# A change to a kernel

A Trainium2 kernel in Tile for eight cores. Each change is traced through the code before it is run; then its result is given, and at the end why.

## The reference

~~~python
import jax, jax.numpy as jnp
from jax import lax
import numpy as np
D_MODEL = 2048
BATCH = 1
SEQ = 512
DEPTH = 1
CHUNK = 64
Q_BLOCK = 128
SB_HEADS = 8
SB_HEAD_DIM = 128
SB_WIDTH = SB_HEADS * SB_HEAD_DIM
SGU_GROUPS = 8
SGU_GROUP_DIM = 128
SGU_WIDTH = SGU_GROUPS * SGU_GROUP_DIM
SGU_LEN = 128
D_FF = 4 * D_MODEL
IN_COLS = 3 * SB_WIDTH + 2 * SGU_WIDTH + 2 * D_MODEL
EPS = 1e-6
kernel_name = "hybrid_stickbreak_sgu_block"
def rms_norm(x, g):
    xf = x.astype(jnp.float32)
    y = xf * lax.rsqrt(jnp.mean(xf * xf, axis=-1, keepdims=True) + EPS)
    return (y * g.astype(jnp.float32)).astype(x.dtype)
def layer_norm(x, g, b):
    xf = x.astype(jnp.float32)
    mu = jnp.mean(xf, axis=-1, keepdims=True)
    xc = xf - mu
    y = xc * lax.rsqrt(jnp.mean(xc * xc, axis=-1, keepdims=True) + EPS)
    return (y * g.astype(jnp.float32) + b.astype(jnp.float32)).astype(x.dtype)
def stick_breaking_attention(q, k, v):
    seq = q.shape[2]
    scale = SB_HEAD_DIM ** -0.5
    outs = []
    for blk in range(seq // Q_BLOCK):
        q0 = blk * Q_BLOCK
        kend = q0 + Q_BLOCK
        qb = q[:, :, q0:kend].astype(jnp.float32)
        kb = k[:, :, :kend].astype(jnp.float32)
        vb = v[:, :, :kend]
        z = jnp.einsum('bhtd,bhsd->bhts', qb, kb) * scale
        t_idx = q0 + jnp.arange(Q_BLOCK)[:, None]
        s_idx = jnp.arange(kend)[None, :]
        past = s_idx < t_idx
        log_keep = jnp.where(past, jax.nn.log_sigmoid(-z), 0.0)
        tail = lax.cumsum(log_keep, axis=3, reverse=True) - log_keep
        log_a = jax.nn.log_sigmoid(z) + tail
        a = jnp.where(past, jnp.exp(log_a), 0.0)
        outs.append(jnp.einsum('bhts,bhsd->bhtd', a.astype(v.dtype), vb))
    return jnp.concatenate(outs, axis=2)
def spatial_gating(u, v, ln_g, ln_b, w_s, b_s):
    bsz, seq, _ = v.shape
    v = layer_norm(v, ln_g, ln_b)
    vc = v.reshape(bsz, seq // SGU_LEN, SGU_LEN, SGU_GROUPS, SGU_GROUP_DIM)
    pos = jnp.arange(SGU_LEN)
    mask = (pos[None, :] // CHUNK) <= (pos[:, None] // CHUNK)
    w = jnp.where(mask[None], w_s, jnp.zeros_like(w_s))
    mixed = jnp.einsum('gij,bcjgd->bcigd', w, vc) + b_s.T[:, :, None]
    return u * mixed.reshape(bsz, seq, SGU_WIDTH)
def setup_float32(seed: int = 0) -> dict:
    key = jax.random.key(0)
    ks = jax.random.split(key, 16)
    f32 = jnp.float32
    nrm = lambda k, shape, s: jax.random.normal(k, shape, f32) * s
    return {
        "x": nrm(ks[0], (BATCH, SEQ, D_MODEL), 1.0),
        "g_mix": 1.0 + nrm(ks[1], (DEPTH, D_MODEL), 0.05),
        "w_in": nrm(ks[2], (DEPTH, D_MODEL, IN_COLS), D_MODEL ** -0.5),
        "g_q": 1.0 + nrm(ks[3], (DEPTH, SB_HEADS, SB_HEAD_DIM), 0.05),
        "g_k": 1.0 + nrm(ks[4], (DEPTH, SB_HEADS, SB_HEAD_DIM), 0.05),
        "sgu_ln_g": 1.0 + nrm(ks[5], (DEPTH, SGU_WIDTH), 0.05),
        "sgu_ln_b": nrm(ks[6], (DEPTH, SGU_WIDTH), 0.02),
        "w_spatial": nrm(ks[7], (DEPTH, SGU_GROUPS, SGU_LEN, SGU_LEN), SGU_LEN ** -0.5),
        "b_spatial": 1.0 + nrm(ks[8], (DEPTH, SGU_GROUPS, SGU_LEN), 0.05),
        "w_oa": nrm(ks[9], (DEPTH, SB_WIDTH, D_MODEL), SB_WIDTH ** -0.5),
        "w_ob": nrm(ks[10], (DEPTH, SGU_WIDTH, D_MODEL), SGU_WIDTH ** -0.5),
        "w_out": nrm(ks[11], (DEPTH, D_MODEL, D_MODEL), D_MODEL ** -0.5),
        "g_ff": 1.0 + nrm(ks[12], (DEPTH, D_MODEL), 0.05),
        "w_ff1": nrm(ks[13], (DEPTH, D_MODEL, D_FF), D_MODEL ** -0.5),
        "w_ff2": nrm(ks[14], (DEPTH, D_FF, D_MODEL), D_FF ** -0.5),
    }
def reference_float32(x, g_mix, w_in, g_q, g_k, sgu_ln_g, sgu_ln_b, w_spatial, b_spatial,
              w_oa, w_ob, w_out, g_ff, w_ff1, w_ff2):
    bsz, seq, _ = x.shape
    splits = [SB_WIDTH, 2 * SB_WIDTH, 3 * SB_WIDTH,
              3 * SB_WIDTH + SGU_WIDTH, 3 * SB_WIDTH + 2 * SGU_WIDTH,
              3 * SB_WIDTH + 2 * SGU_WIDTH + D_MODEL]
    for l in range(DEPTH):
        h = rms_norm(x, g_mix[l])
        proj = h @ w_in[l]
        q, k, v_sb, u, v_sg, gate_a, gate_b = jnp.split(proj, splits, axis=-1)
        q = rms_norm(q.reshape(bsz, seq, SB_HEADS, SB_HEAD_DIM), g_q[l])
        k = rms_norm(k.reshape(bsz, seq, SB_HEADS, SB_HEAD_DIM), g_k[l])
        v_sb = v_sb.reshape(bsz, seq, SB_HEADS, SB_HEAD_DIM)
        o = stick_breaking_attention(q.transpose(0, 2, 1, 3), k.transpose(0, 2, 1, 3),
                                     v_sb.transpose(0, 2, 1, 3))
        y_a = o.transpose(0, 2, 1, 3).reshape(bsz, seq, SB_WIDTH) @ w_oa[l]
        u = jax.nn.gelu(u, approximate=False)
        v_sg = jax.nn.gelu(v_sg, approximate=False)
        s = spatial_gating(u, v_sg, sgu_ln_g[l], sgu_ln_b[l], w_spatial[l], b_spatial[l])
        y_b = s @ w_ob[l]
        merged = jax.nn.sigmoid(gate_a) * y_a + jax.nn.sigmoid(gate_b) * y_b
        x = x + merged @ w_out[l]
        h2 = rms_norm(x, g_ff[l])
        x = x + jnp.square(jax.nn.relu(h2 @ w_ff1[l])) @ w_ff2[l]
    return x
_drawn_inputs = setup_float32
def setup_float32(seed=0):
    import zlib
    import numpy as np
    out = dict(_drawn_inputs(seed))
    spreads = {}
    factors = {'g_q': 7.947, 'g_k': 7.617, 'sgu_ln_g': 3.799, 'sgu_ln_b': 8.0, 'b_spatial': 3.626}
    for name, (base, spread) in spreads.items():
        noise = np.random.default_rng([zlib.crc32(name.encode()), seed]).standard_normal(out[name].shape)
        drawn = base * np.exp(spread * noise) if base else spread * noise
        out[name] = __import__('jax').numpy.asarray(drawn.astype(out[name].dtype))
    for name, factor in factors.items():
        out[name] = (out[name] * factor).astype(out[name].dtype)
    return out
def setup_inputs():
    return {k: jnp.asarray(v).astype(jnp.bfloat16) for k, v in setup_float32(0).items()}
def reference(**inputs):
    out = reference_float32(**{k: v.astype(jnp.float32) for k, v in inputs.items()})
    return jax.tree.map(lambda v: v.astype(jnp.bfloat16), out)
~~~

## The kernel

This version passes the check below.

~~~python
import concourse.bass as bass
from concourse import mybir
BF = mybir.dt.bfloat16
F32 = mybir.dt.float32
ALU = mybir.AluOpType
ACT = mybir.ActivationFunctionType
CORES = ("core_a", "core_b", "hbm")
GROUPS = [list(range(8))]
EPS = 1e-6
NEG = -30000.0
def input_shard_spec():
    return {
        "x": (None, None, CORES),
        "g_mix": (None, CORES),
        "g_q": (None, CORES, None),
        "g_k": (None, CORES, None),
        "sgu_ln_g": (None, CORES),
        "sgu_ln_b": (None, CORES),
        "w_spatial": (None, CORES, None, None),
        "b_spatial": (None, CORES, None),
        "w_oa": (None, None, CORES),
        "w_ob": (None, None, CORES),
        "w_out": (None, None, CORES),
        "g_ff": (None, CORES),
        "w_ff1": (None, None, CORES),
        "w_ff2": (None, None, CORES),
    }
def kernel(tc, ins, outs):
    nc = tc.nc
    PE, V, S, G, SP = nc.tensor, nc.vector, nc.scalar, nc.gpsimd, nc.sync
    out = outs[0]
    x = ins["x"]
    ET = mybir.EngineType
    DEP = mybir.DependencyInfo(mybir.DependencyClass.Sync, mybir.DependencyReason.DATA)
    with (
        tc.sbuf_pool(name="const", bufs=1) as cp,
        tc.sbuf_pool(name="acts", bufs=1) as ap_,
        tc.sbuf_pool(name="tmp", bufs=4) as tp,
        tc.psum_pool(name="mm", bufs=4) as mmp,
        tc.psum_pool(name="zz", bufs=2) as zzp,
        tc.psum_pool(name="sm", bufs=2) as smp,
        tc.manual_schedule(engines={ET.PE, ET.Activation, ET.DVE, ET.SP}),
    ):
        last = {}
        T = {}
        waiting = []
        def defer(n, fn):
            waiting.append([n, fn])
        def MM(*a, **k):
            last["pe"] = PE.matmul(*a, **k)
            for w in waiting:
                w[0] -= 1
            while waiting and waiting[0][0] <= 0:
                waiting.pop(0)[1]()
        def TR(*a):
            last["pe"] = PE.transpose(*a)
        def mm(dt=F32, shape=None):
            return mmp.tile(shape or [128, 512], dt, name="mm", tag="mm")
        def sm(shape, dt=F32):
            return smp.tile(shape, dt, name="sm", tag="sm")
        def A(i, shape, name):
            return ap_.tile(shape, BF, name=name, tag=f"A{i}")
        xo = ap_.tile([128, 4, 256], BF, name="xo")
        S.dma_start(out=xo[:], in_=x[0].rearrange("(t p) c -> p t c", p=128))
        pid = SP.partition_id()
        w_in = ins["w_in"]
        sp_loads = []
        def load_win(tile, c0, col, n):
            for kh in range(2):
                d = SP.dma_start(
                    out=tile[:, kh * 8:(kh + 1) * 8, c0:c0 + n],
                    in_=w_in[0, kh * 1024:(kh + 1) * 1024, bass.ds(pid * n + col, n)].rearrange("(k p) c -> p k c", p=128),
                )
                sp_loads.append(d)
        stag = cp.tile([128, 128], BF, name="stag")
        stag2 = cp.tile([128, 128], BF, name="stag2")
        zer = cp.tile([128, 512], BF, name="zer")
        V.memset(stag[:], 0.0)
        V.memset(zer[:], 0.0)
        S.dma_start(out=stag[0:2, :], in_=ins["g_mix"][0, :].rearrange("(k p) -> k p", p=128))
        S.preload_act_table_set("gelu_and_others")
        onesf = cp.tile([128, 128], F32, name="onesf")
        V.memset(onesf[:], 1.0)
        identf = cp.tile([128, 128], F32, name="identf")
        G.affine_select(out=identf[:], in_=onesf[:], compare_op=ALU.is_equal, fill=0.0, base=0, pattern=[[-1, 128]], channel_multiplier=1)
        ident = cp.tile([128, 128], BF, name="ident")
        V.tensor_copy(ident[:], identf[:])
        mhalf = cp.tile([128, 4], F32, name="mhalf")
        V.memset(mhalf[:], -0.5)
        V.memset(stag2[:], 0.0)
        w_ga = A(4, [128, 16, 256], "w_ga")
        w_vv = A(5, [128, 16, 256], "w_vv")
        w_qk = A(6, [128, 16, 256], "w_qk")
        w_gb = A(7, [128, 16, 256], "w_gb")
        w_u = ap_.tile([128, 16, 128], BF, name="w_u", tag="G0")
        load_win(w_ga, 0, 5120, 256)
        def load_rest(behind):
            first = len(sp_loads)
            load_win(w_qk, 0, 0, 128)
            load_win(w_qk, 128, 1024, 128)
            load_win(w_vv, 0, 2048, 128)
            load_win(w_vv, 128, 4096, 128)
            load_win(w_u, 0, 3072, 128)
            load_win(w_gb, 0, 7168, 256)
            tc.add_manual_dep(sp_loads[first].ins, behind.ins.name, DEP, reason="the x exchange goes first")
        wsp = cp.tile([128, 128], BF, name="wsp")
        rows = cp.tile([1, 1, 128], BF, name="rows")
        def load_small():
            G.dma_start(out=stag2[0:1, :], in_=ins["g_q"][0, :, :])
            G.dma_start(out=stag2[1:2, :], in_=ins["g_k"][0, :, :])
            G.dma_start(out=stag2[2:3, :], in_=ins["sgu_ln_g"][:, :])
            G.dma_start(out=stag2[3:5, :], in_=ins["g_ff"][0, :].rearrange("(k p) -> k p", p=128))
            G.dma_start(out=wsp[:], in_=ins["w_spatial"][0, 0, :, :])
            G.dma_start(out=stag2[5:6, :], in_=ins["sgu_ln_b"][:, :])
            G.dma_start(out=rows[:, 0, :], in_=ins["b_spatial"][0, :, :])
        w_ab = ap_.tile([128, 2, 8, 256], BF, name="w_ab", tag="w_ab")
        w_ob, w_oa = w_ab[:, 0], w_ab[:, 1]
        w1 = [ap_.tile([128, 16, 256], BF, name=f"w1_{i}") for i in range(4)]
        w2 = [ap_.tile([128, 8, 2, 256], BF, name="w2_0")]
        queue = []
        def later(dst, src):
            queue.append((dst, src))
        def halves(tile, src, n):
            r = src.rearrange("(k p) c -> p k c", p=128)
            for kh in range(2):
                later(tile[:, kh * n:(kh + 1) * n, :], r[:, kh * n:(kh + 1) * n, :])
        later(w_ob, ins["w_ob"][0].rearrange("(k p) c -> p k c", p=128))
        later(w_oa, ins["w_oa"][0].rearrange("(k p) c -> p k c", p=128))
        def later_wo():
            T["w_o"] = ap_.tile([128, 16, 256], BF, name="w_o", tag="w_o")
            r_ = ins["w_out"][0].rearrange("(k p) c -> p k c", p=128)
            for kh in (1, 0):
                queue.insert(2, (T["w_o"][:, kh * 8:(kh + 1) * 8, :], r_[:, kh * 8:(kh + 1) * 8, :]))
        for i in range(4):
            halves(w1[i], ins["w_ff1"][0, :, i * 256:(i + 1) * 256], 8)
        def later_w2(i):
            for j in range(2):
                later(w2[i][:, :, j, :], ins["w_ff2"][0].rearrange("(r f j p) c -> p f j r c", r=8, f=4, j=2, p=128)[:, i, j])
        def pace(n=1):
            for _ in range(n):
                if queue:
                    dst, src = queue.pop(0)
                    d = SP.dma_start(out=dst, in_=src)
                    tc.add_manual_dep(d.ins, last["pe"].ins.name, DEP, reason="pace the weight loads")
        pc = cp.tile([128, 2], F32, name="pc")
        pc2 = cp.tile([128, 8], F32, name="pc2")
        gq = cp.tile([128, 1], F32, name="gq")
        trif = cp.tile([128, 128], F32, name="trif")
        tri = cp.tile([128, 128], BF, name="tri")
        mneg = cp.tile([128, 128], BF, name="mneg")
        nones = cp.tile([128, 128], BF, name="nones")
        epsc = cp.tile([128, 1], F32, name="epsc")
        nident = cp.tile([128, 128], BF, name="nident")
        onesm = cp.tile([128, 128], BF, name="onesm")
        gk, lng, gff, nlnb = pc2[:, 1:2], pc2[:, 2:3], pc2[:, 3:5], pc2[:, 6:7]
        G.affine_select(out=trif[:], in_=onesf[:], compare_op=ALU.is_ge, fill=0.0, base=0, pattern=[[-1, 128]], channel_multiplier=1)
        def warmup(warm, n):
            for _ in range(n):
                PE.matmul(warm[:], zer[:, 0:128], zer[:], start=True, stop=True)
        def first_consts():
            ps = sm([128, 128], BF)
            TR(ps[:], stag[:], ident[:])
            V.tensor_copy(pc[:], ps[:, 0:2])
        def more_consts():
            V.tensor_scalar(tri[:], trif[:], -1.0, None, ALU.mult)
            V.tensor_scalar(mneg[:], trif[:], NEG, None, ALU.mult)
            V.memset(epsc[:], EPS)
            V.memset(onesm[:], 1.0 / 128.0)
        cur = {}
        def open_group(outs_, n):
            cur["cm"] = tc.collective(replica_groups=GROUPS, shared_outs=outs_, sems=n)
            cur["cc"] = cur["cm"].__enter__()
            cur["i"] = 0
        def close_group():
            cur["cm"].__exit__(None, None, None)
        def allgather(dst, src):
            cc, i = cur["cc"], cur["i"]
            cur["i"] += 1
            cc.remote_dma_broadcast_einops(dst, src, remote_sem=cc.sems[i], repeat="R p f -> S p R f")
            cc.wait_inc(cc.sems[i], 16, acquire=[dst])
        xT = [A(2, [128, 2, 8, 2, 128], "xT0"), A(3, [128, 8, 2, 2, 128], "xT1")]
        x_snd = ap_.tile([128, 4, 2, 128], BF, name="x_snd", tag="xsnd")
        ssq = cp.tile([128, 4], F32, name="ssq")
        ssq_all = cp.tile([128, 8, 4], F32, name="ssq_all")
        r = cp.tile([128, 4], F32, name="r")
        rT = cp.tile([128, 512], F32, name="rT")
        def xk(h, k):
            return xT[0][:, :, k // 2, k % 2, :] if h == 0 else xT[1][:, k // 2, :, k % 2, :]
        def xkt(tb, k):
            return xT[0][:, tb, k // 2, k % 2, :] if tb < 2 else xT[1][:, k // 2, tb - 2, k % 2, :]
        def prep(tb):
            pt = mm(BF, [128, 2, 128])
            for m in range(2):
                TR(pt[:, m, :], xo[:, tb, m * 128:(m + 1) * 128], ident[:])
            d = V.tensor_tensor(x_snd[:, tb], pt[:], pc[:].unsqueeze(2).to_broadcast([128, 2, 128]), ALU.mult)
            if tb < 2:
                allgather(xT[0][:, tb].rearrange("p r m t -> p r (m t)"), x_snd[:, tb].rearrange("p m t -> p (m t)"))
            elif tb == 3:
                allgather(xT[1][:].rearrange("p r b m t -> p r (b m t)"), x_snd[:, 2:4].rearrange("p b m t -> p (b m t)"))
            jk = tp.tile([128, 256], BF, name="jk0", tag="jk", bufs=2)
            S.activation(jk[:], xo[:, tb, :], ACT.Square, accum_out=ssq[:, tb:tb + 1])
            return d
        def stat():
            V.tensor_reduce(r[:], ssq_all[:].rearrange("p r t -> p t r"), mybir.AxisListType.X, ALU.add)
            V.tensor_scalar(r[:], r[:], 1.0 / 2048.0, EPS, ALU.mult, ALU.add)
            G.tensor_tensor(r[:], r[:], mhalf[:], ALU.pow)
        rd = [cp.tile([128, 2, 128], BF, name=f"rd{h}") for h in range(2)]
        def rdiag(h):
            for b in range(2):
                rc = r[:, 2 * h + b:2 * h + b + 1]
                V.tensor_scalar(rd[h][:, b], nident[:], rc, None, ALU.mult)
        def rbc(h):
            ps = sm([128, 256])
            MM(ps[:], nones[:], rd[h][:].rearrange("p a b -> p (a b)"), start=True, stop=True)
            V.tensor_copy(rT[:, hs(h)], ps[:])
        def hs(h):
            return slice(h * 256, h * 256 + 256)
        def rTb(h):
            return rT[:, hs(h)].unsqueeze(1).to_broadcast([128, 2, 256])
        def proj(ps, w, h, m):
            for k in range(16):
                MM(ps, w[:, k, m * 128:(m + 1) * 128], xk(h, k), start=(k == 0), stop=(k == 15))
        tga = ap_.tile([128, 2, 2, 256], F32, name="tga")
        tgb = ap_.tile([128, 2, 2, 256], F32, name="tgb")
        def gate_evac(ps, tg, h):
            V.tensor_tensor(tg[:, h], ps[:], rTb(h), ALU.mult)
        def gate_tanh(tg, h):
            S.activation(tg[:, h], tg[:, h], ACT.Tanh, scale=0.5)
        v_sb = ap_.tile([128, 4, 128], BF, name="v_sb")
        vg = ap_.tile([128, 4, 128], F32, name="vg")
        st = cp.tile([128, 4, 2], F32, name="st")
        def vv(tb):
            ps = mm(F32, [128, 256])
            for k in range(16):
                MM(ps[:], xkt(tb, k), w_vv[:, k, :], start=(k == 0), stop=(k == 15))
            S.mul(vg[:, tb, :], ps[:, 128:256], r[:, tb:tb + 1])
            V.tensor_scalar(v_sb[:, tb, :], ps[:, 0:128], r[:, tb:tb + 1], None, ALU.mult)
        def vgelu():
            for tb in range(4):
                S.activation(vg[:, tb, :], vg[:, tb, :], ACT.Gelu, accum_out=st[:, tb, 0:1])
                jk = tp.tile([128, 128], F32, name="jk", tag="jk", bufs=2)
                V.scalar_tensor_tensor(jk[:], vg[:, tb, :], 1.0, vg[:, tb, :], ALU.mult, ALU.mult, accum_out=st[:, tb, 1:2])
        st_all = cp.tile([128, 8, 8], F32, name="st_all")
        tot = cp.tile([128, 8], F32, name="tot")
        mom = cp.tile([128, 4], F32, name="mom")
        rstd = cp.tile([128, 4], F32, name="rstd")
        vn = ap_.tile([128, 4, 128], BF, name="vn")
        def ln_exchange():
            allgather(st_all[:], st[:].rearrange("p a b -> p (a b)"))
        def ln_stats():
            V.tensor_reduce(tot[:], st_all[:].rearrange("p r a -> p a r"), mybir.AxisListType.X, ALU.add)
            V.scalar_tensor_tensor(rstd[:], tot[:, 0:8:2], 1.0 / 1048576.0, tot[:, 0:8:2], ALU.mult, ALU.mult)
            V.scalar_tensor_tensor(rstd[:], tot[:, 1:8:2], 1.0 / 1024.0, rstd[:], ALU.mult, ALU.subtract)
            V.tensor_scalar(rstd[:], rstd[:], 0.0, EPS, ALU.max, ALU.add)
            G.tensor_tensor(rstd[:], rstd[:], mhalf[:], ALU.pow)
            V.tensor_scalar(mom[:], tot[:, 0:8:2], 1.0 / 1024.0, None, ALU.mult)
        def ln_apply():
            for tb in range(4):
                V.tensor_scalar(vn[:, tb, :], vg[:, tb, :], mom[:, tb:tb + 1], rstd[:, tb:tb + 1], ALU.subtract, ALU.mult)
        wT = cp.tile([128, 128], BF, name="wT")
        bias2 = cp.tile([128, 128], F32, name="bias2")
        def spatial_consts():
            ps = sm([128, 128], BF)
            TR(ps[:], stag2[:], ident[:])
            V.tensor_copy(pc2[:], ps[:, 0:8])
            V.tensor_scalar(gq[:], pc2[:, 0:1], 128.0 ** -0.5, None, ALU.mult)
            V.tensor_scalar(nlnb, pc2[:, 5:6], -1.0, None, ALU.mult)
        def spatial_consts1():
            ps = sm([128, 128], BF)
            TR(ps[:], wsp[:], ident[:])
            V.tensor_copy(wT[:], ps[:])
            V.memset(wT[64:128, 0:64], 0.0)
        nrow = cp.tile([128, 128], F32, name="nrow")
        def spatial_consts2():
            ps = sm([128, 2, 128])
            MM(ps[:, 0], nones[:], wT[:], start=True, stop=True)
            MM(ps[:, 1], nones[0:1, :], rows[:, 0, :], start=True, stop=True)
            V.tensor_scalar(nrow[:], ps[:, 1], -1.0, None, ALU.mult)
            V.scalar_tensor_tensor(bias2[:], ps[:, 0], nlnb, nrow[:], ALU.mult, ALU.add)
        qn = ap_.tile([128, 512], BF, name="qn")
        kn = ap_.tile([128, 512], BF, name="kn")
        qs = [None, None]
        sq = [None, None]
        facs = [None, None]
        def qk_evac(h, ps):
            qs[h] = tp.tile([128, 2, 256], F32, name="qs", tag="f2")
            V.tensor_tensor(qs[h][:], ps[:], rTb(h), ALU.mult)
            sq[h] = tp.tile([128, 512], BF, name="sq", tag="b1", bufs=6)
            S.activation(sq[h][:], qs[h][:].rearrange("p a b -> p (a b)"), ACT.Square)
        def qk_norm(h):
            ms = sm([128, 512])
            MM(ms[:], onesm[:], sq[h][:], start=True, stop=True)
            fac = facs[h] = tp.tile([128, 2, 256], F32, name="fac", tag="f2")
            facf = fac[:].rearrange("p a b -> p (a b)")
            S.activation(facf, ms[:], ACT.Ln, bias=epsc[:, 0:1])
            S.activation(facf, facf, ACT.Exp, scale=-0.5)
        def qk_scale(h):
            fac = facs[h]
            V.scalar_tensor_tensor(qn[:, hs(h)], qs[h][:, 0, :], gq[:, 0:1], fac[:, 0, :], ALU.mult, ALU.mult)
            V.scalar_tensor_tensor(kn[:, hs(h)], qs[h][:, 1, :], gk, fac[:, 1, :], ALU.mult, ALU.mult)
        ug = ap_.tile([128, 512], F32, name="ug")
        def uproj(h):
            ps = mm(F32, [128, 256])
            proj(ps[:], w_u, h, 0)
            V.tensor_tensor(ug[:, hs(h)], ps[:], rT[:, hs(h)], ALU.mult)
        def ugelu():
            S.activation(ug[:], ug[:], ACT.Gelu)
        o_snd = ap_.tile([128, 2, 256], BF, name="o_snd")
        s_snd = ap_.tile([128, 512], BF, name="s_snd")
        def sgu():
            ps = sm([128, 4, 128])
            for b in range(4):
                MM(ps[:, b, :], vn[:, b, :], wT[:], start=True, stop=True)
            t1 = tp.tile([128, 4, 128], F32, name="t1", tag="f2")
            V.scalar_tensor_tensor(t1[:], ps[:], lng, bias2[:].unsqueeze(1).to_broadcast([128, 4, 128]), ALU.mult, ALU.add)
            for h in range(2):
                V.tensor_tensor(s_snd[:, hs(h)], t1[:, 2 * h:2 * h + 2].rearrange("p a b -> p (a b)"), ug[:, hs(h)], ALU.mult)
            for h in range(2):
                allgather(T["s_all"][:, h], s_snd[:, hs(h)])
        class Att:
            def __init__(self, h):
                self.h, self.nb = h, 2 * h + 2
                self.width = [512] * h + [384]
                self.hi, self.at, self.z, self.m, self.sp = [], [], [], [], []
                self.cols = []
                for sb in range(self.nb):
                    t0 = 128 if sb == self.nb - 1 else 0
                    self.cols.append((sb // 2, (sb % 2) * 256, 256 - t0, t0))
            def scores(self, p):
                h = self.h
                if h == 0:
                    zt = mm()
                else:
                    zt = zzp.tile([128, 512], F32, name="zz", tag="zz")
                self.z.append(zt)
                for sb in (2 * p, 2 * p + 1):
                    _, c0, n, t0 = self.cols[sb]
                    first = sb % 2 == 0
                    diag = sb >= 2 * h
                    MM(zt[:, c0:c0 + n], kn[:, sb * 128:(sb + 1) * 128], qn[:, h * 256 + t0:h * 256 + 256], start=first, stop=not diag, skip_group_check=True)
                    if diag:
                        MM(zt[:, c0:c0 + 128], ident[:], mneg[:], start=False, stop=True, skip_group_check=True)
            def soft_a(self, p):
                w, z = self.width[p], self.z[p]
                m = tp.tile([128, 512], F32, name="att_m", tag="f2")
                V.tensor_scalar(m[:, 0:w], z[:, 0:w], 30.0, None, ALU.min)
                S.activation(m[:, 0:w], m[:, 0:w], ACT.Exp)
                S.activation(m[:, 0:w], m[:, 0:w], ACT.Ln, bias=1.0)
                self.m.append(m)
            def soft_b(self, p):
                w, z, m = self.width[p], self.z[p], self.m[p]
                sp = tp.tile([128, 512], F32, name="att_sp", tag="f2")
                V.tensor_tensor(sp[:, 0:w], m[:, 0:w], z[:, 0:w], ALU.max)
                a = tp.tile([128, 512], BF, name="att_hi", tag="b1", bufs=6)
                V.tensor_copy(a[:, 0:w], sp[:, 0:w])
                self.hi.append(a)
                self.sp.append(sp)
            def soft_c(self, p):
                w = self.width[p]
                V.tensor_tensor(self.m[p][:, 0:w], self.sp[p][:, 0:w], self.hi[p][:, 0:w], ALU.subtract)
            def tails(self):
                nb, cols = self.nb, self.cols
                for sb in range(nb - 1, -1, -1):
                    p, c0, n, t0 = cols[sb]
                    zt = self.z[p]
                    MM(zt[:, c0:c0 + n], tri[:], self.hi[p][:, c0:c0 + n], start=False, stop=sb == nb - 1, skip_group_check=True)
                    for s2 in range(sb + 1, nb):
                        p2, c2, n2, t2 = cols[s2]
                        d = t2 - t0
                        MM(zt[:, c0 + d:c0 + d + n2], nones[:], self.hi[p2][:, c2:c2 + n2], start=False, stop=s2 == nb - 1, skip_group_check=True)
                    if sb % 2 == 0:
                        w = self.width[p]
                        a = tp.tile([128, 512], BF, name="att_a", tag="at", bufs=2)
                        m = self.m[p]
                        V.tensor_tensor(m[:, 0:w], zt[:, 0:w], m[:, 0:w], ALU.subtract)
                        S.activation(a[:, 0:w], m[:, 0:w], ACT.Exp)
                        self.at.insert(0, a)
            def values(self):
                h = self.h
                po = sm([128, 256])
                for sb, (p, c0, n, t0) in enumerate(self.cols):
                    MM(po[:, t0:256], v_sb[:, sb, :], self.at[p][:, c0:c0 + n], start=(sb == 0), stop=(sb == self.nb - 1))
                V.tensor_copy(o_snd[:, h, :], po[:])
                allgather(T["o_all"][:, h], o_snd[:, h, :])
        m_snd = ap_.tile([128, 2, 2, 256], BF, name="m_snd")
        m_all = [None, None]
        def merge_a(h):
            pa = mm(F32, [128, 2, 256])
            for m in range(2):
                for k in range(8):
                    MM(pa[:, m, :], w_oa[:, k, m * 128:(m + 1) * 128], T["o_all"][:, h, k, :], start=(k == 0), stop=(k == 7))
            V.scalar_tensor_tensor(tga[:, h], tga[:, h], 1.0, pa[:], ALU.add, ALU.mult)
        def merge_b(h):
            for m in range(2):
                pb = mm(F32, [128, 256])
                for k in range(8):
                    MM(pb[:], w_ob[:, k, m * 128:(m + 1) * 128], T["s_all"][:, h, k, :], start=(k == 0), stop=(k == 7))
                tb_ = tp.tile([128, 256], F32, name="mb", tag="f1", bufs=2)
                V.scalar_tensor_tensor(tb_[:], tgb[:, h, m, :], 1.0, pb[:], ALU.add, ALU.mult)
                V.tensor_tensor(m_snd[:, h, m, :], tb_[:], tga[:, h, m, :], ALU.add)
                allgather(m_all[h][:, m], m_snd[:, h, m, :])
        xn = ap_.tile([128, 4, 256], BF, name="xn")
        g_all = [None, None]
        sx = cp.tile([128, 4], F32, name="sx")
        sx_all = cp.tile([128, 8, 4], F32, name="sx_all")
        rr2 = cp.tile([128, 4], F32, name="rr2")
        def wout(h):
            def send(b):
                tb = 2 * h + b
                pt = sm([128, 2, 128], BF)
                for m in range(2):
                    TR(pt[:, m, :], xn[:, tb, m * 128:(m + 1) * 128], ident[:])
                V.tensor_tensor(T["g_snd"][:, tb], pt[:], gff.unsqueeze(2).to_broadcast([128, 2, 128]), ALU.mult)
                allgather(g_all[h][:, b], T["g_snd"][:, tb].rearrange("p a b -> p (a b)"))
                if tb == 3:
                    allgather(sx_all[:], sx[:])
                    close_group()
            for b in range(2):
                tb = 2 * h + b
                ps = mm(F32, [128, 256])
                n = 0
                for m in range(2):
                    for rk in range(8):
                        MM(ps[:], m_all[h][:, m, rk, b * 128:(b + 1) * 128], T["w_o"][:, rk * 2 + m, :], start=(n == 0), stop=(n == 15))
                        n += 1
                V.scalar_tensor_tensor(xn[:, tb, :], ps[:], 0.5, xo[:, tb, :], ALU.mult, ALU.add)
                jk = tp.tile([128, 256], BF, name="jk2", tag="jk", bufs=2)
                S.activation(jk[:], xn[:, tb, :], ACT.Square, accum_out=sx[:, tb:tb + 1])
                defer(8, lambda b=b: send(b))
        def ff_scale():
            V.tensor_reduce(rr2[:], sx_all[:].rearrange("p r t -> p t r"), mybir.AxisListType.X, ALU.add)
            V.tensor_scalar(rr2[:], rr2[:], 1.0 / 2048.0, EPS, ALU.mult, ALU.add)
            V.reciprocal(rr2[:], rr2[:])
        act_tag = [[2, 3, 4, 5], [6, 7, 0, 1]]
        act_all = [None, None]
        def ff1(h):
            for fp in range(4):
                ps = mm(F32, [128, 2, 2, 128])
                for j in range(2):
                    for k in range(16):
                        MM(ps[:, j], w1[fp][:, k, j * 128:(j + 1) * 128],
                           g_all[h][:, :, k // 2, (k % 2) * 128:(k % 2) * 128 + 128], start=(k == 0), stop=(k == 15))
                if h == 0 and fp == 0:
                    for hh in range(2):
                        act_all[hh] = [A(act_tag[hh][f], [128, 8, 512], f"act{hh}{f}") for f in range(4)]
                    open_group([a[:] for hh in range(2) for a in act_all[hh]], 8)
                a = tp.tile([128, 512], BF, name="ft", tag="ft", bufs=3)
                pf = ps[:].rearrange("p a b c -> p (a b c)")
                rl = tp.tile([128, 512], F32, name="rl", tag="f2")
                S.activation(rl[:], pf, ACT.Relu)
                V.tensor_tensor(a[:], rl[:], pf, ALU.mult)
                allgather(act_all[h][fp][:], a[:])
                yield fp
        y_snd = ap_.tile([128, 4, 256], BF, name="y_snd")
        def ff2(tb):
            h, b = tb // 2, tb % 2
            if tb == 0:
                for hh in range(2):
                    full[hh] = ap_.tile([128, 2, 2048], BF, name=f"full{hh}", tag=("G0", "o_all")[hh])
                open_group([f[:] for f in full], 8)
            f = full[h][:, b, :].rearrange("p (r c) -> p r c", r=8)
            o = out[0, tb * 128:(tb + 1) * 128, :].rearrange("p (r c) -> p r c", r=8)
            for c0, c1 in (((0, 256),) if tb < 3 else ((0, 64), (64, 128), (128, 192), (192, 224), (224, 256))):
                ps = mm(F32, [128, c1 - c0])
                n = 0
                for fp in range(4):
                    for rk in range(8):
                        for j in range(2):
                            MM(ps[:], act_all[h][fp][:, rk, j * 256 + b * 128:j * 256 + b * 128 + 128], w2[fp][:, rk, j, c0:c1], start=(n == 0), stop=(n == 63))
                            n += 1
                V.scalar_tensor_tensor(y_snd[:, tb, c0:c1], ps[:], rr2[:, tb:tb + 1], xn[:, tb, c0:c1], ALU.mult, ALU.add)
                for p0, p1 in ((0, 128),):
                    allgather(f[p0:p1, :, c0:c1], y_snd[p0:p1, tb, c0:c1])
                    SP.dma_start(out=o[p0:p1, :, c0:c1], in_=f[p0:p1, :, c0:c1])
        full = [None, None]
        T["o_all"] = ap_.tile([128, 2, 8, 256], BF, name="o_all", tag="o_all")
        T["s_all"] = ap_.tile([128, 2, 8, 256], BF, name="s_all", tag="s_all")
        open_group([xT[0][:], xT[1][:], ssq_all[:]], 4)
        first_consts()
        for tb in range(4):
            d = prep(tb)
        allgather(ssq_all[:], ssq[:])
        close_group()
        load_rest(d)
        load_small()
        warmup(zzp.tile([128, 512], F32, name="warm", tag="zz"), 7)
        V.memset(nones[:], -1.0)
        V.tensor_scalar(nident[:], identf[:], -1.0, None, ALU.mult)
        more_consts()
        stat()
        rdiag(0)
        rdiag(1)
        pg = [mm(F32, [128, 2, 256]) for _ in range(2)]
        for tb in range(4):
            h, b = tb // 2, tb % 2
            for m in range(2):
                for k in range(16):
                    MM(pg[h][:, m, b * 128:(b + 1) * 128], w_ga[:, k, m * 128:(m + 1) * 128], xkt(tb, k), start=(k == 0), stop=(k == 15))
        def evac(h):
            rbc(h)
            gate_evac(pg[h], tga, h)
            gate_tanh(tga, h)
        ps = mm(F32, [128, 2, 256])
        ps2 = mm(F32, [128, 2, 256])
        defer(4, lambda: evac(0))
        defer(12, lambda: evac(1))
        proj(ps[:, 0, :], w_qk, 0, 0)
        proj(ps2[:, 0, :], w_qk, 1, 0)
        S.preload_act_table_set("natural_log_exp_and_others")
        for h in range(2):
            m_all[h] = A(h, [128, 2, 8, 256], f"m_all{h}")
        open_group([T["o_all"][:], T["s_all"][:], st_all[:], m_all[0][:], m_all[1][:]], 9)
        defer(4, spatial_consts)
        defer(10, spatial_consts1)
        proj(ps[:, 1, :], w_qk, 0, 1)
        qk_evac(0, ps)
        defer(12, lambda: qk_norm(0))
        spatial_consts2()
        later_wo()
        proj(ps2[:, 1, :], w_qk, 1, 1)
        pace(2)
        qk_evac(1, ps2)
        qk_scale(0)
        att = [Att(0), Att(1)]
        defer(12, lambda: qk_norm(1))
        vv(0)
        pace(2)
        qk_scale(1)
        att[0].scores(0)
        att[0].soft_a(0)
        att[0].soft_b(0)
        vv(1)
        pace(2)
        att[1].scores(0)
        att[1].soft_a(0)
        att[0].soft_c(0)
        att[1].scores(1)
        att[1].soft_a(1)
        def mid():
            att[0].tails()
            att[1].soft_b(0)
            att[1].soft_b(1)
            att[1].soft_c(1)
            att[1].soft_c(0)
        defer(16, mid)
        vv(2)
        pace(2)
        defer(26, att[0].values)
        vv(3)
        defer(16, att[1].tails)
        uproj(0)
        S.preload_act_table_set("gelu_and_others")
        vgelu()
        ln_exchange()
        uproj(1)
        ugelu()
        defer(10, att[1].values)
        ps = mm(F32, [128, 2, 256])
        proj(ps[:, 0, :], w_gb, 0, 0)
        ln_stats()
        proj(ps[:, 1, :], w_gb, 0, 1)
        pace(2)
        gate_evac(ps, tgb, 0)
        gate_tanh(tgb, 0)
        ln_apply()
        ps = mm(F32, [128, 2, 256])
        defer(20, sgu)
        proj(ps[:, 0, :], w_gb, 1, 0)
        proj(ps[:, 1, :], w_gb, 1, 1)
        gate_evac(ps, tgb, 1)
        gate_tanh(tgb, 1)
        pace(1)
        merge_a(0)
        merge_b(0)
        pace(1)
        merge_a(1)
        for h in range(2):
            g_all[h] = ap_.tile([128, 2, 8, 256], BF, name=f"g_all{h}", tag=("G0", "o_all")[h])
        merge_b(1)
        close_group()
        open_group([g_all[0][:], g_all[1][:], sx_all[:]], 5)
        T["g_snd"] = ap_.tile([128, 4, 2, 128], BF, name="g_snd", tag="xsnd")
        wout(0)
        wout(1)
        w2.append(ap_.tile([128, 8, 2, 256], BF, name="w2_1", tag="w_ab"))
        w2.append(ap_.tile([128, 8, 2, 256], BF, name="w2_2", tag="s_all"))
        w2.append(ap_.tile([128, 8, 2, 256], BF, name="w2_3", tag="w_o"))
        for i in range(4):
            later_w2(i)
        for h in range(2):
            for fp in ff1(h):
                if h == 0:
                    pace(2)
        close_group()
        assert not queue, len(queue)
        ff_scale()
        for tb in range(4):
            ff2(tb)
        close_group()
~~~

## The check

Each version is built for the chip and then run in the instruction-level simulator with its race detector on. The run must end, and the outputs must be finite and agree with the reference within bounds. A version can fail by a data race, a semaphore race, a deadlock, NaN or inf, wrong values, a read of memory that it has not written, or a refusal by the build. The simulator fills memory that was never written with NaN and refuses most reads of bytes that still belong to an earlier tile. Tile gives a tile its slot at its first write; tiles of one tag take their slots in the order in which the code first writes them, while other ready work may be reordered; a deadlock over slots is found when the kernel is built.

## Change 1, to the kernel above

~~~diff
--- before.py
+++ after.py
@@ -61,7 +61,9 @@
         def A(i, shape, name):
             return ap_.tile(shape, BF, name=name, tag=f"A{i}")
         xo = ap_.tile([128, 4, 256], BF, name="xo")
-        S.dma_start(out=xo[:], in_=x[0].rearrange("(t p) c -> p t c", p=128))
+        xr = x[0].rearrange("(t p) c -> p t c", p=128)
+        S.dma_start(out=xo[:, 0:1], in_=xr[:, 0:1])
+        S.dma_start(out=xo[:, 1:4], in_=xr[:, 1:4])
         pid = SP.partition_id()
         w_in = ins["w_in"]
         sp_loads = []
@@ -72,19 +74,18 @@
                     in_=w_in[0, kh * 1024:(kh + 1) * 1024, bass.ds(pid * n + col, n)].rearrange("(k p) c -> p k c", p=128),
                 )
                 sp_loads.append(d)
-        stag = cp.tile([128, 128], BF, name="stag")
+        pc = cp.tile([128, 2], BF, name="pc")
+        S.dma_start(out=pc[:], in_=ins["g_mix"][0, :].rearrange("(k p) -> p k", p=128))
+        S.preload_act_table_set("gelu_and_others")
         stag2 = cp.tile([128, 128], BF, name="stag2")
         zer = cp.tile([128, 512], BF, name="zer")
-        V.memset(stag[:], 0.0)
-        V.memset(zer[:], 0.0)
-        S.dma_start(out=stag[0:2, :], in_=ins["g_mix"][0, :].rearrange("(k p) -> k p", p=128))
-        S.preload_act_table_set("gelu_and_others")
         onesf = cp.tile([128, 128], F32, name="onesf")
         V.memset(onesf[:], 1.0)
+        V.memset(zer[:], 0.0)
         identf = cp.tile([128, 128], F32, name="identf")
         G.affine_select(out=identf[:], in_=onesf[:], compare_op=ALU.is_equal, fill=0.0, base=0, pattern=[[-1, 128]], channel_multiplier=1)
         ident = cp.tile([128, 128], BF, name="ident")
-        V.tensor_copy(ident[:], identf[:])
+        id_op = V.tensor_copy(ident[:], identf[:])
         mhalf = cp.tile([128, 4], F32, name="mhalf")
         V.memset(mhalf[:], -0.5)
         V.memset(stag2[:], 0.0)
@@ -93,8 +94,14 @@
         w_qk = A(6, [128, 16, 256], "w_qk")
         w_gb = A(7, [128, 16, 256], "w_gb")
         w_u = ap_.tile([128, 16, 128], BF, name="w_u", tag="G0")
-        load_win(w_ga, 0, 5120, 256)
-        def load_rest(behind):
+        def load_ga(k0, k1):
+            return SP.dma_start(
+                out=w_ga[:, k0:k1, :],
+                in_=w_in[0, k0 * 128:k1 * 128, bass.ds(pid * 256 + 5120, 256)].rearrange("(k p) c -> p k c", p=128),
+            )
+        load_ga(0, 8)
+        load_ga(8, 12)
+        def load_rest():
             first = len(sp_loads)
             load_win(w_qk, 0, 0, 128)
             load_win(w_qk, 128, 1024, 128)
@@ -102,7 +109,7 @@
             load_win(w_vv, 128, 4096, 128)
             load_win(w_u, 0, 3072, 128)
             load_win(w_gb, 0, 7168, 256)
-            tc.add_manual_dep(sp_loads[first].ins, behind.ins.name, DEP, reason="the x exchange goes first")
+            tc.add_manual_dep(sp_loads[first].ins, last["pe"].ins.name, DEP, reason="the x exchange goes first")
         wsp = cp.tile([128, 128], BF, name="wsp")
         rows = cp.tile([1, 1, 128], BF, name="rows")
         def load_small():
@@ -110,9 +117,11 @@
             G.dma_start(out=stag2[1:2, :], in_=ins["g_k"][0, :, :])
             G.dma_start(out=stag2[2:3, :], in_=ins["sgu_ln_g"][:, :])
             G.dma_start(out=stag2[3:5, :], in_=ins["g_ff"][0, :].rearrange("(k p) -> k p", p=128))
-            G.dma_start(out=wsp[:], in_=ins["w_spatial"][0, 0, :, :])
+            d1 = G.dma_start(out=wsp[:], in_=ins["w_spatial"][0, 0, :, :])
             G.dma_start(out=stag2[5:6, :], in_=ins["sgu_ln_b"][:, :])
-            G.dma_start(out=rows[:, 0, :], in_=ins["b_spatial"][0, :, :])
+            d2 = G.dma_start(out=rows[:, 0, :], in_=ins["b_spatial"][0, :, :])
+            for d_ in (d1, d2):
+                tc.add_manual_dep(d_.ins, id_op.ins.name, DEP, reason="the identity goes first")
         w_ab = ap_.tile([128, 2, 8, 256], BF, name="w_ab", tag="w_ab")
         w_ob, w_oa = w_ab[:, 0], w_ab[:, 1]
         w1 = [ap_.tile([128, 16, 256], BF, name=f"w1_{i}") for i in range(4)]
@@ -142,7 +151,6 @@
                     dst, src = queue.pop(0)
                     d = SP.dma_start(out=dst, in_=src)
                     tc.add_manual_dep(d.ins, last["pe"].ins.name, DEP, reason="pace the weight loads")
-        pc = cp.tile([128, 2], F32, name="pc")
         pc2 = cp.tile([128, 8], F32, name="pc2")
         gq = cp.tile([128, 1], F32, name="gq")
         trif = cp.tile([128, 128], F32, name="trif")
@@ -157,10 +165,6 @@
         def warmup(warm, n):
             for _ in range(n):
                 PE.matmul(warm[:], zer[:, 0:128], zer[:], start=True, stop=True)
-        def first_consts():
-            ps = sm([128, 128], BF)
-            TR(ps[:], stag[:], ident[:])
-            V.tensor_copy(pc[:], ps[:, 0:2])
         def more_consts():
             V.tensor_scalar(tri[:], trif[:], -1.0, None, ALU.mult)
             V.tensor_scalar(mneg[:], trif[:], NEG, None, ALU.mult)
@@ -178,30 +182,28 @@
             cur["i"] += 1
             cc.remote_dma_broadcast_einops(dst, src, remote_sem=cc.sems[i], repeat="R p f -> S p R f")
             cc.wait_inc(cc.sems[i], 16, acquire=[dst])
-        xT = [A(2, [128, 2, 8, 2, 128], "xT0"), A(3, [128, 8, 2, 2, 128], "xT1")]
-        x_snd = ap_.tile([128, 4, 2, 128], BF, name="x_snd", tag="xsnd")
-        ssq = cp.tile([128, 4], F32, name="ssq")
-        ssq_all = cp.tile([128, 8, 4], F32, name="ssq_all")
+        xT = [A(2, [128, 2, 8, 256], "xT0"), A(3, [128, 2, 8, 264], "xT1")]
+        x_snd = ap_.tile([128, 1032], BF, name="x_snd", tag="xsnd")
+        ssq = x_snd[:, 1024:1032].bitcast(F32)
+        ssq_all = xT[1][:, 1, :, 256:264].bitcast(F32)
         r = cp.tile([128, 4], F32, name="r")
         rT = cp.tile([128, 512], F32, name="rT")
         def xk(h, k):
-            return xT[0][:, :, k // 2, k % 2, :] if h == 0 else xT[1][:, k // 2, :, k % 2, :]
+            return xT[h][:, :, k // 2, (k % 2) * 128:(k % 2) * 128 + 128]
         def xkt(tb, k):
-            return xT[0][:, tb, k // 2, k % 2, :] if tb < 2 else xT[1][:, k // 2, tb - 2, k % 2, :]
+            return xT[tb // 2][:, tb % 2, k // 2, (k % 2) * 128:(k % 2) * 128 + 128]
         def prep(tb):
             pt = mm(BF, [128, 2, 128])
             for m in range(2):
                 TR(pt[:, m, :], xo[:, tb, m * 128:(m + 1) * 128], ident[:])
-            d = V.tensor_tensor(x_snd[:, tb], pt[:], pc[:].unsqueeze(2).to_broadcast([128, 2, 128]), ALU.mult)
-            if tb < 2:
-                allgather(xT[0][:, tb].rearrange("p r m t -> p r (m t)"), x_snd[:, tb].rearrange("p m t -> p (m t)"))
-            elif tb == 3:
-                allgather(xT[1][:].rearrange("p r b m t -> p r (b m t)"), x_snd[:, 2:4].rearrange("p b m t -> p (b m t)"))
+            d = V.tensor_tensor(x_snd[:, tb * 256:tb * 256 + 256].rearrange("p (m t) -> p m t", m=2), pt[:], pc[:].unsqueeze(2).to_broadcast([128, 2, 128]), ALU.mult)
             jk = tp.tile([128, 256], BF, name="jk0", tag="jk", bufs=2)
             S.activation(jk[:], xo[:, tb, :], ACT.Square, accum_out=ssq[:, tb:tb + 1])
+            n = 264 if tb == 3 else 256
+            allgather(xT[tb // 2][:, tb % 2, :, 0:n], x_snd[:, tb * 256:tb * 256 + n])
             return d
         def stat():
-            V.tensor_reduce(r[:], ssq_all[:].rearrange("p r t -> p t r"), mybir.AxisListType.X, ALU.add)
+            V.tensor_reduce(r[:], ssq_all.rearrange("p r t -> p t r"), mybir.AxisListType.X, ALU.add)
             V.tensor_scalar(r[:], r[:], 1.0 / 2048.0, EPS, ALU.mult, ALU.add)
             G.tensor_tensor(r[:], r[:], mhalf[:], ALU.pow)
         rd = [cp.tile([128, 2, 128], BF, name=f"rd{h}") for h in range(2)]
@@ -457,10 +459,10 @@
             if tb == 0:
                 for hh in range(2):
                     full[hh] = ap_.tile([128, 2, 2048], BF, name=f"full{hh}", tag=("G0", "o_all")[hh])
-                open_group([f[:] for f in full], 8)
+                open_group([f[:] for f in full], 6)
             f = full[h][:, b, :].rearrange("p (r c) -> p r c", r=8)
             o = out[0, tb * 128:(tb + 1) * 128, :].rearrange("p (r c) -> p r c", r=8)
-            for c0, c1 in (((0, 256),) if tb < 3 else ((0, 64), (64, 128), (128, 192), (192, 224), (224, 256))):
+            for c0, c1 in (((0, 256),) if tb < 3 else ((0, 112), (112, 208), (208, 256))):
                 ps = mm(F32, [128, c1 - c0])
                 n = 0
                 for fp in range(4):
@@ -475,15 +477,15 @@
         full = [None, None]
         T["o_all"] = ap_.tile([128, 2, 8, 256], BF, name="o_all", tag="o_all")
         T["s_all"] = ap_.tile([128, 2, 8, 256], BF, name="s_all", tag="s_all")
-        open_group([xT[0][:], xT[1][:], ssq_all[:]], 4)
-        first_consts()
-        for tb in range(4):
-            d = prep(tb)
-        allgather(ssq_all[:], ssq[:])
+        open_group([xT[0][:], xT[1][:]], 4)
+        warm = zzp.tile([128, 512], F32, name="warm", tag="zz")
+        warmup(warm, 4)
+        evs = [prep(tb) for tb in range(4)]
         close_group()
-        load_rest(d)
+        d = load_ga(12, 16)
+        tc.add_manual_dep(d.ins, evs[1].ins.name, DEP, reason="the first x exchange goes first")
         load_small()
-        warmup(zzp.tile([128, 512], F32, name="warm", tag="zz"), 7)
+        warmup(warm, 9)
         V.memset(nones[:], -1.0)
         V.tensor_scalar(nident[:], identf[:], -1.0, None, ALU.mult)
         more_consts()
@@ -496,6 +498,8 @@
             for m in range(2):
                 for k in range(16):
                     MM(pg[h][:, m, b * 128:(b + 1) * 128], w_ga[:, k, m * 128:(m + 1) * 128], xkt(tb, k), start=(k == 0), stop=(k == 15))
+                    if tb == 0 and m == 0 and k == 0:
+                        load_rest()
         def evac(h):
             rbc(h)
             gate_evac(pg[h], tga, h)
~~~

### Trace

1. The hunks, in order.
 - x load: `xo` arrives by two ACT-queue DMAs, block 0 and blocks 1 to 3.
 - Constants: `stag` and its transpose go. `pc` becomes bf16 [128,2], loaded directly. The `zer` memset moves, and `id_op` names the identity copy.
 - `load_ga` loads `w_ga` in k pieces 0-8, 8-12, 12-16. `load_rest` takes no argument and hangs on `last["pe"]`.
 - `load_small`: two G DMAs get a dependency on `id_op`.
 - `first_consts` is removed.
 - `xT`, `x_snd`, `ssq`, `ssq_all`: new layouts, with the statistics held as fp32 views inside bf16 tiles (tags A3, xsnd).
 - `prep` gathers once per block; `stat` reads the view.
 - `ff2`: 6 semaphores, last block in 3 column pieces.
 - Start: group outputs are two tiles, warmup is split 4 + 9, and `load_rest` is called from the first gate matmul.

2. x load. `TR(pt[:, m, :], xo[:, tb, ...])` reads block tb. Block 0 is written by the first DMA and 1 to 3 by the second, so all four are covered and Tile waits on the writer of each.

3. `pc`. `g_mix` has 256 values per core. `"(k p) -> p k"` with p=128 puts value k*128+p at pc[p,k], the same placement as the old transpose of two rows. The source's last dim steps 128 elements. The Trainium skill says that a strided last dim lowers to one descriptor per element, so this is 256 short descriptors, far below 65,535 per engine: slow but legal. Whether the builder asks for a permission on such a pattern is not shown. The input is bf16 already, so the bf16 tile loses nothing. In `prep`, VectorE takes one PSUM input (`pt`) and one SBUF input (`pc`), which respects the one-PSUM-input limit. `pc` and `stag` have no other user.

4. `zer` and the identity. `V.memset(zer[:], 0.0)` stands before the first `warmup(warm, 4)`. `id_op` needs `identf` from G. Could `d1` on the G queue block that `affine_select`? The dependency chain is affine_select, id_op, d1, and `affine_select` is earlier in code, so the edges form no cycle.

5. `w_ga` loads. The pieces cover k = 0..15 once: rows 0-1023, 1024-1535, 1536-2047. The column offset `pid*256+5120` matches the old `pid*n+col` with n=256. Piece 12-16 waits on `evs[1]`, VectorE's product for block 1. That needs `xo`, `pc` and `ident`, none of them from SP, so SP cannot stall on itself.

6. `load_rest`. On the first trip (tb=0, m=0, k=0) `MM` sets `last["pe"]` and then `load_rest()` runs. `sp_loads` is empty then because `load_ga` does not append, so `first` is 0 and `sp_loads[0]` is the first `w_qk` load. SP order is ga(0,8), ga(8,12), ga(12,16), w_qk and the others. The matmul at k=0 needs ga(0,8) and `xT[0]` block 0 only. The one at k=12 needs ga(12,16), which is ahead of the blocked DMA on SP. No cycle. `w_qk` is first read by `proj(ps[:, 0, :], w_qk, 0, 0)`, after the loop, so its writes precede the read in code.

7. New layouts. `xT[0]` is 2*8*256*2 = 8192 bytes and `xT[1]` is 2*8*264*2 = 8448. `xkt(tb,k)` takes block tb%2, rank k//2, columns (k%2)*128 to +128: for tb=0,k=0 columns 0-127 of rank 0; for tb=2,k=5 columns 128-255 of rank 2; for tb=3,k=15 columns 128-255 of rank 7. That matches `x_snd` columns tb*256 + m*128 + t, where `prep` writes m and t. `xk(h,k)` is [128,2,128] over the two blocks, so time order is kept.

8. fp32 views. `ssq` starts at byte 2048 of `x_snd` and spans 16 bytes, four fp32. `ssq_all` starts at element 8*264+256 = 2368, byte 4736, with rank pitch 528 bytes. All are multiples of 4, so element alignment holds. Its shape is [128,8,4], as `stat`'s `"p r t -> p t r"` expects.

9. Is the tail complete when sent? At tb=3, n=264 sends columns 768 to 1031: 256 data columns and the 8 statistic columns. The four `accum_out=ssq[:, tb:tb+1]` writes come earlier in code, since `S.activation` now stands before `allgather`. They land in the bytes the gather reads, so Tile has an overlapping write for each. Block 2 of `xT[1]` never gets columns 256-263, and no reader touches them: `xk` and `xkt` stop at 255 and `stat` uses block index 1. `acquire=[dst]` for tb=3 covers 0:264, so `stat` and the matmuls have their wait.

10. Could the gather do arithmetic on the halves of the fp32 words? It moves bf16 to bf16, which is a copy. The low half of an fp32 may look like a bf16 NaN (about 1 in 256 of 4096 words over the cores), but nothing computes on it as bf16. Whether the simulator tests moved bf16 values for NaN is not shown; this stays a residual risk.

11. Semaphores. First group: tb = 0, 1, 2, 3 make 4 gathers against `sems` 4. `ff2`: one each for tb 0 to 2, plus (0,112), (112,208), (208,256), makes 6 against 6, and the widths 112+96+48 are 256. Each index has its own `wait_inc` of 16. Every piece fits one PSUM bank (448 bytes at most).

12. Slots. `warm` takes one of two `zz` slots and is last written by the 9 later matmuls. `att[1].scores` asks for two later, after it is released. PE order is program order, and the warmup needs only `zer`. `g_snd` (2048 bytes) shares xsnd (2064) after all x gathers. `act01..` on A3 comes after `stat` and every `xT` read.

13. Space. The former sum, acts 176128, tmp 22528 and const about 10.5 KB, is near 209 KB against about 212992, so the change must be counted: +256 (A3), +16 (xsnd), -256 (stag), -16 (ssq), -128 (ssq_all), -4 (pc) = -132 bytes. Rounded up to 128-byte units it is +256 +128 -256 -128 -128 = -128. It shrinks.

14. Weighing. The riskiest new access is the fp32 statistics riding in `xT[1][:, 1, :, 256:264]`; it is closed by `n = 264 if tb == 3 else 256` standing after the activation, and by the acquire over the same `dst`. No certain fault was found. Remaining doubt lies in builder rules for the element-wise `pc` load and in NaN tests on packed words. The forecast is a pass.

Verdict before the run: it passes the check (chance of passing: 77 in 100).

### Result

The version produced NaN or inf.

~~~text
concourse.bass_interp.WorkerFailure: Worker process crashed during simulation: 1 (exit code 1), 4 (exit code 1), 7 (exit code 1), 8 (exit code 1)
Worker 1 raised bass_rust.NonfiniteError: x_snd_161 has 1 nan elements, 0.002959280303030303%
(The other workers' errors are in this exception's `raised`, and on stderr.)
~~~

## Trying a fix

Step 10 left this open. 0.002959280303030303% is 1 in 33792, which is 128*264: the source of the tb=3 gather, where `x_snd`'s fp32 `ssq` halves are read as bf16. A repair must send the statistics as finite bf16 numbers, here a rounded part plus its remainder.

~~~diff
--- before.py
+++ after.py
@@ -185,6 +185,6 @@
         xT = [A(2, [128, 2, 8, 256], "xT0"), A(3, [128, 2, 8, 264], "xT1")]
         x_snd = ap_.tile([128, 1032], BF, name="x_snd", tag="xsnd")
-        ssq = x_snd[:, 1024:1032].bitcast(F32)
-        ssq_all = xT[1][:, 1, :, 256:264].bitcast(F32)
+        ssq = cp.tile([128, 4], F32, name="ssq")
+        ssq_all = xT[1][:, 1, :, 256:264]
         r = cp.tile([128, 4], F32, name="r")
         rT = cp.tile([128, 512], F32, name="rT")
@@ -201,8 +201,12 @@
             S.activation(jk[:], xo[:, tb, :], ACT.Square, accum_out=ssq[:, tb:tb + 1])
             n = 264 if tb == 3 else 256
+            if tb == 3:
+                V.tensor_copy(x_snd[:, 1024:1028], ssq[:])
+                V.tensor_tensor(x_snd[:, 1028:1032], ssq[:], x_snd[:, 1024:1028], ALU.subtract)
             allgather(xT[tb // 2][:, tb % 2, :, 0:n], x_snd[:, tb * 256:tb * 256 + n])
             return d
         def stat():
-            V.tensor_reduce(r[:], ssq_all.rearrange("p r t -> p t r"), mybir.AxisListType.X, ALU.add)
+            V.tensor_reduce(tot[:], ssq_all.rearrange("p r t -> p t r"), mybir.AxisListType.X, ALU.add)
+            V.tensor_tensor(r[:], tot[:, 0:4], tot[:, 4:8], ALU.add)
             V.tensor_scalar(r[:], r[:], 1.0 / 2048.0, EPS, ALU.mult, ALU.add)
             G.tensor_tensor(r[:], r[:], mhalf[:], ALU.pow)
~~~

All 264 columns now hold finite bf16 numbers, and the rounded part plus remainder keeps about 16 bits of each sum. The tail still rides in the fourth gather, so four semaphores remain right. `ssq` regains its small slot, which fits the space step 13 freed; `tot` is rewritten by `ln_stats` later. VectorE now waits for the last Square, without a cycle. The remaining risk is a race or later fault that the early stop hid. Chance of passing: 83 in 100.

The patched version passed the check.

The run confirms that the patched version passes, though it was not run on a chip. The patch cures the fault that the check reports: every element the gather sends is now a finite bf16 number. It keeps the single fourth gather but gives up exact fp32 sums. "A repair must send the statistics as finite bf16 numbers" is too strict, since the original kernel sent an F32 `ssq` in a gather of its own.

## Why change 1 failed

The deciding rule comes from the message: the simulator tests a sent operand in its access dtype. Before the change, an F32 `ssq` was gathered into an F32 `ssq_all`, so each sum was read whole and no mantissa half stood alone as a bf16 value.

On a chip the push copies the bytes, the receiver reads them back as fp32, and only the checker objects.

The trace in hindsight. Step 10 reached the spot and let it go: "Whether the simulator tests moved bf16 values for NaN is not shown; this stays a residual risk." Its own figures, 1 in 256 of 4096 words, give about 16 NaN patterns over the eight cores, so their presence was nearly certain and only the checker's reaction was open. The check lists "NaN or inf" as a failure beside "wrong values", without tying that entry to an output. That wording, with the bf16 slice in `allgather`, made a failure likelier than the forecast allowed.

Step 14 then called these same statistics the riskiest access but closed it with the order of writes and the acquire, which answer a race and not a dtype question; it left the NaN test on packed words as a remaining doubt and still forecast a pass.

The byte offsets of step 8 and the space sum of step 13 recount correctly. The doubt in step 3 over the element-wise `pc` load is settled by the patched version, which leaves that load in place and passes.

To carry over. When a change packs fp32 data into a bf16 tile through `bitcast`, check the dtype under which every send reads those bytes and count the low halves that form a NaN or an inf. The simulator here rejects such a sent operand even if nothing computes on it as bf16.
